# A change to a kernel

A Trainium2 kernel in raw Bass. Each change is traced through the code before it is run; then its result is given, and at the end why.

## The inputs

From the reference program:

~~~python
D_MODEL = 1024
BATCH = 1
SEQ = 512
DEPTH = 1
DEC_BATCH = 8
DEC_SEQ = 8
PAST_LEN = 4096
PAGE_SIZE = 128
EPS = 1e-6
D_FF = ((8 * D_MODEL // 3 + 127) // 128) * 128
GLA_WIDTH = D_MODEL // 2
GLA_HEADS = 4
GLA_DV = GLA_WIDTH // GLA_HEADS
GLA_DK = GLA_DV // 2
GLA_QK_WIDTH = GLA_HEADS * GLA_DK
GLA_GATE_RANK = 16
GLA_TAU = 16.0
GLA_CHUNK = 16
S5_WIDTH = D_MODEL - GLA_WIDTH
S5_P = 16
S5_GROUPS = S5_WIDTH // S5_P
S5_N = 64
S5_DT_MIN = 0.001
S5_DT_MAX = 0.1
MIX_WIDTH = GLA_WIDTH + S5_WIDTH
CROSS_HEADS = 4
CROSS_DH = D_MODEL // CROSS_HEADS
MEM_LEN = 256
IN_SIZES = (GLA_QK_WIDTH, GLA_QK_WIDTH, GLA_WIDTH, GLA_GATE_RANK, GLA_WIDTH, S5_WIDTH)
IN_WIDTH = sum(IN_SIZES)
SPLIT_POINTS = tuple(int(s) for s in np.cumsum(IN_SIZES)[:-1])
kernel_name = "hymba_gla_s5_macaron_decode_step"
~~~

The reference program's inputs, by name, type and shape:

~~~text
x_prompt: float32 [1, 512, 1024]
x_sample: float32 [8, 8, 1024]
state_gla: float32 [1, 8, 4, 64, 128]
state_s5_re: float32 [1, 8, 32, 64]
state_s5_im: float32 [1, 8, 32, 64]
cache_mem_k: float32 [1, 8, 256, 4, 256]
cache_mem_v: float32 [1, 8, 256, 4, 256]
mem_prompt: float32 [1, 256, 1024]
g_ffn1: float32 [1, 1024]
w_ffn1_gu: float32 [1, 1024, 5632]
w_ffn1_down: float32 [1, 2816, 1024]
g_mix: float32 [1, 1024]
w_in: float32 [1, 1024, 2064]
w_gla_gate: float32 [1, 16, 256]
b_gla_gate: float32 [1, 256]
g_gla_out: float32 [1, 128]
s5_lambda_re: float32 [1, 32, 64]
s5_lambda_im: float32 [1, 32, 64]
s5_log_dt: float32 [1, 32]
s5_b_re: float32 [1, 32, 64, 16]
s5_b_im: float32 [1, 32, 64, 16]
s5_c_re: float32 [1, 32, 16, 64]
s5_c_im: float32 [1, 32, 16, 64]
s5_d: float32 [1, 32, 16]
s5_w_glu: float32 [1, 32, 16, 16]
s5_b_glu: float32 [1, 32, 16]
w_out: float32 [1, 1024, 1024]
g_cross: float32 [1, 1024]
g_mem: float32 [1, 1024]
w_cq: float32 [1, 1024, 1024]
w_ckv: float32 [1, 1024, 2048]
w_co: float32 [1, 1024, 1024]
g_ffn2: float32 [1, 1024]
w_ffn2_gu: float32 [1, 1024, 5632]
w_ffn2_down: float32 [1, 2816, 1024]
g_final: float32 [1024]
~~~

## The kernel

This version passes the check below. Parts that the changes do not touch are left out, as marked.

~~~python
import math
from contextlib import ExitStack
import concourse.bass as bass
from concourse import mybir
F32 = mybir.dt.float32
F32R = mybir.dt.float32r
I32 = mybir.dt.int32
ALU = mybir.AluOpType
ACT = mybir.ActivationFunctionType
AX = mybir.AxisListType.X
P = 128
D = 1024
KD = D // P
TP, NB, BT = 512, 8, 8
TS = NB * BT
T = TP + TS
TH = T // 2
NT = (T + P - 1) // P
# ... lines 19 to 24 left out
CH = 64
# ... lines 26 to 32 left out
CD = 256
# ... lines 34 to 39 left out
C_ID, C_SCAN, C_MASK, C_CHUNK, C_BATCH = 0, P, P + T, P + T + 7 * CH, P + T + 7 * CH + C5P
C_END = C_BATCH + NB
G_FFN1, G_MIX, G_CROSS, G_FFN2, G_FINAL, G_MEM = range(6)
def hymba_kernel(nc, A, O, consts):
    with ExitStack() as ctx:
# ... lines 45 to 50 left out
        def S(name):
            if name not in sems:
                sems[name] = ctx.enter_context(nc.semaphore(name))
            return sems[name]
        cst = sb("cst", [P, C_END])
        ident = cst[:, C_ID:C_ID + P]
# ... lines 57 to 60 left out
        mean_d, mean_dv = sb("mean_d", [P, P]), sb("mean_dv", [P, P])
        gains = sb("gains", [P, 6, KD])
        eps = sb("eps", [P, 1])
# ... lines 64 to 66 left out
        xh = sb("xh", [P, KD, T], F32R)
        xl = sb("xl", [P, KD, T], F32R)
# ... lines 69 to 75 left out
        sq = sb("sq", [P, 2, T])
        R = sb("R", [P, T])
        gua = sb("gua", [P, 3, T])
        gs, us, act = (gua[:, i, :] for i in range(3))
        mst = sb("mst", [P, 6])
# ... lines 81 to 95 left out
        def bank(b, *dims, at=0, rows=P):
            n = 1
            for d in dims:
                n *= d
            v = PS[0:rows, :, :].rearrange("p b n -> p (b n)")[:, b * 512 + at:b * 512 + at + n]
            if len(dims) == 1:
                return v
            names = "abcd"[:len(dims)]
            return v.rearrange(f"p ({' '.join(names)}) -> p {' '.join(names)}",
                               **{k: d for k, d in zip(names[1:], dims[1:])})
# ... lines 106 to 141 left out
        x0s = view(AR, 4160, NB, G)
        dd = AR[0:P5, 4416:4416 + G]
        prep = AR[:, 4448:5120]
        WT = view(AR, 5120, G, L5, P5)
        Kt = AR[0:P5, 5120:9216].rearrange("p (g j) -> p g j", g=G)
# ... lines 147 to 152 stand in the diff
        UT = AR[0:C5, 8 * T:8 * T + 4096].rearrange("p (g s q) -> p g s q", g=G, s=L5)
        zin = view(Hs, 0, G, C5P)
        zz = view(Hs, 2048, G, C5P)
        dw_buf = [view(Hs, 8192 + 512 * i, 448) for i in range(2)]
        Y2 = Hs[0:C5, 0:4096].rearrange("p (t j) -> p t j", t=L5)
# ... lines 158 to 161 left out
        sig, sog = view(MM, 1280, T), gs
# ... lines 163 to 165 left out
        KVN = view(MM, 4096, 2, 2 * D)
        mh = view(ARr, 8 * T, KD, M)
        ml = view(ARr, 0, KD, M)
        mnat = view(MM, 2048, 2, D)
        msq = view(MM, 0, D)
# ... lines 171 to 173 left out
        KB = [view(Hs, 2048 * i, 2, D) for i in range(4)]
        KB += [view(Xs, 4096, 2, D), view(Xs, 6144, 2, D), KB[0], KB[1]]
        VB = [KB[2], KB[3], KB[4], KB[5], view(MM, 0, 2, D), view(MM, 2048, 2, D), view(AR, 2048, 2, D), KB[4]]
# ... lines 177 to 184 left out
        PTz = view(AR, 0, 2, H, NB, 4 * BT)
        ROWS = dict(prompt=(1, 2, 4, 5), decode=(3, 6))
        EXPS = dict(prompt=(4, 8, 12, 17), decode=(13, 18))
        TURNS = dict(prompt=(1, 2, 3, 5), decode=(4, 6))
        yy = PR[:, 0:8, :]
# ... lines 190 to 197 stand in the diff
            at = cols
            if len(cols) == 3:
                c0, c1, step = cols
                at = [(i // 2) * step + (c0, c1)[i % 2] for i in range(nblk)]
            groups.append(dict(kind=kind, src=src, n=nblk, K=K, row0=row0, at=at, n0=n0, **kw))
        def ffn(which):
            f0 = 0
            for i, nf in enumerate(FGROUPS):
                add("gu", A[f"w_ffn{which}_gu"], 2 * nf, KD, 0, (f0 * P, F + f0 * P, P), f0=f0 + (which - 1) * FT)
                add("down", A[f"w_ffn{which}_down"], KD, nf, f0 * P, (0, P, 2 * P),
# ... lines 208 to 210 left out
        add("proj", A["w_in"], 8, KD, 0, [D + RANK + (4 + i) * P for i in range(4)] + [i * P for i in range(4)])
        add("proj", A["w_in"], 8, KD, 0, [(4 + i) * P for i in range(4)] + [D + RANK + i * P for i in range(4)])
        add("kv", A["w_ckv"], 16, KD, 0, (0, P, 2 * P))
        add("down", A["w_out"], KD, KD, 0, (0, P, 2 * P), norm=2, half=False)
        add("q", A["w_cq"], KD, KD, 0, (0, P, 2 * P))
        add("down", A["w_co"], KD, KD, 0, (0, P, 2 * P), norm=3, half=False)
        ffn(2)
        W_IN, KV, W_OUT, W_Q, W_O, FFN2 = 6, 8, 9, 10, 11, 12
        blocks = [(g, i) for g in groups for i in range(g["n"])]
# ... lines 220 to 226 stand in the diff
        mm_done = S("mm_done")
        ps_free = S("ps_free")
        sq_ready, acc_ready = S("sq_ready"), S("acc_ready")
        x_hi, x_lo = S("x_hi"), S("x_lo")
        acc_zero = S("acc_zero")
        ss, rt, r_ready = S("ss"), S("rt"), S("r_ready")
        g_scaled, g_act, u_scaled, hid, hid_hi, hid_lo = (S(n) for n in (
            "g_scaled", "g_act", "u_scaled", "hid", "hid_hi", "hid_lo"))
# ... lines 235 to 249 left out
        def _(e):
            def load_x(k):
                e.dma_start(xin[:, 0:4, k * P:(k + 2) * P],
                            A["x_prompt"][0, :, k * P:(k + 2) * P].rearrange("(n p) d -> p n d", p=P)).then_inc(kb_in[k // 2], 16)
            def parameters(i):
                with nc.allow_non_contiguous_dma(reason="16-column rows of w_in, small parameters"):
                    if i == 1:
                        for a in range(2):
                            e.dma_start(nat2[0:G, 0, a * 64:(a + 1) * 64], A["s5_lambda_re"][0]).then_inc(S("d_s5"), 16)
                            e.dma_start(nat2[0:G, 1, a * 64:(a + 1) * 64], A["s5_lambda_im"][0]).then_inc(S("d_s5"), 16)
                        e.dma_start(sm[:, 0, :], A["s5_log_dt"].broadcast_to([P, G])).then_inc(S("d_s5"), 16)
                    if 2 <= i <= 3:
# ... lines 262 to 265 left out
                        e.dma_start(nat[:, :, 64 * a:64 * a + 64],
                                    A[("s5_c_re", "s5_c_im")[a]][0].rearrange("(j g) p n -> (g p) j n", j=4)).then_inc(S("d_s5"), 16)
                    if i == 4:
                        e.dma_start(dd, A["s5_d"][0].rearrange("g p -> p g")).then_inc(S("d_s5"), 16)
                        for a, nm in enumerate(("state_s5_re", "state_s5_im")):
                            part = A[nm][0].rearrange("(j b) g n -> (b g) j n", j=2)
                            e.dma_start(x0n[:, :, 64 * a:64 * a + 64], part).then_inc(S("x0n_in"), 16)
                            e.dma_start(x0sn[:, :, 64 * (1 - a):64 * (1 - a) + 64], part).then_inc(S("x0n_in"), 16)
                    if i == 5:
                        e.dma_start(wzg, A["w_in"][0, :, D:D + RANK].rearrange("(k p) r -> p k r", p=P)).then_inc(S("wzg_in"), 16)
                        e.dma_start(wgate[0:RANK, :], A["w_gla_gate"][0]).then_inc(S("d_gla"), 16)
                        e.dma_start(bgate, A["b_gla_gate"][0].rearrange("(f p) -> p f", p=P)).then_inc(S("d_gla"), 16)
                        e.dma_start(ggla, A["g_gla_out"][0].rearrange("(p a) -> p a", a=1)).then_inc(S("d_gla"), 16)
                        e.dma_start(bglu, A["s5_b_glu"][0].rearrange("(j g) p -> (g p) j", j=4)).then_inc(S("glu_in"), 16)
            def load(n):
                g, i = blocks[n]
                K, col = g["K"], g["at"][i]
                if n >= 4:
                    e.wait_ge(w_lo, n - 1)
# ... lines 285 to 303 stand in the diff
                kv_src = A["cache_mem_k" if n < NB else "cache_mem_v"][0, n % NB]
# ... lines 305 to 310 stand in the diff
                if n % 2:
                    parameters((n - 3) // 2)
                s0 = 2 * (n - groups[W_IN]["n0"] - 5)
                if 0 <= s0 < L5:
                    e.wait_ge(S("tt_zero"), 1)
# ... lines 316 to 318 left out
                if n == groups[KV]["n0"] + 5:
                    e.wait_ge(mm_done, groups[KV]["n0"] + 2)
                    for f in range(2):
                        e.dma_start(S0[:, f, :, :], A["state_gla"][0, :, 2 * f:2 * f + 2].rearrange("b q d e -> (q d) b e")).then_inc(S("s0_in"), 16)
# ... lines 323 to 346 left out
            for n in range(groups[W_O]["n0"] + 4, len(blocks)):
                load(n)
# ... lines 349 to 353 left out
            e.wait_ge(y_out, 16 * NT)
        @block.gpsimd
        def _(e):
            e.memset(mean_d[:], 1.0 / D).then_inc(s_const, 1)
            e.memset(mean_dv[:], 1.0 / DV).then_inc(s_const, 1)
            e.memset(eps[:], EPS).then_inc(s_const, 1)
# ... lines 360 to 374 stand in the diff
            def own(ins):
                mark(ins, "pool_own")
            def mul(o, a, b):
                own(TTT(o, a, b, ALU.mult))
            def poly(o, x, coeffs):
                own(TSC(o, x, coeffs[0], coeffs[1], ALU.mult, ALU.add))
                for c in coeffs[2:]:
                    mul(o, o, x)
                    own(TSC(o, o, c, None, ALU.add))
            def exp(o, x, k, pw):
                own(TSC(x, x, 88.0, -87.0, ALU.min, ALU.max))
                own(TSC(k, x, 1.4426950408889634, ROUND, ALU.mult, ALU.add))
                own(TSC(k, k, -ROUND, None, ALU.add))
                for part in (LN2_HI, LN2_LO):
                    own(TSC(pw, k, -part, None, ALU.mult))
                    own(TTT(x, x, pw, ALU.add))
                poly(o, x, [1.0 / math.factorial(i) for i in range(8, -1, -1)])
                own(TSC(k, k, 127.0, 8388608.0, ALU.add, ALU.mult))
# ... lines 393 to 405 left out
            def s5_parameters():
                dt, dr, th, mag, r8, sn, cs, lr, li, t0, t1, t2, fr, fi = (sm[:, i, :] for i in range(14))
                e.wait_ge(S("prep_in"), 9)
# ... lines 409 to 476 left out
                own(TTT(s1[0:64], s1[0:64], t8[0:64], ALU.subtract))
                own(TTT(s1[64:128], s1[64:128], t8[64:128], ALU.add))
                def double():
# ... lines 480 to 483 left out
                    own(TSC(t2, t2, -0.5, 1.5, ALU.mult, ALU.add))
# ... lines 485 to 490 left out
                for w in (1, 2, 4, 8, 16, 32):
                    times(tc[:, :, w:2 * w], sg[:, :, w:2 * w], tc[:, :, 0:w], sg[:, :, 0:w], wide(cs, w), wide(sn, w),
                          view(AR, 0, G, w), view(AR, 2048, G, w))
                    if w < 32:
# ... lines 495 to 501 stand in the diff
            e.memset(TT, 0.0).then_inc(S("tt_zero"), 1)
            e.wait_ge(ps_free, groups[W_IN]["n0"] + 8)
            mark(TSC(PR[:, 4:6, :], PR[:, 4:6, :], DK ** -0.5, None, ALU.mult), "q_ok")
            e.wait_ge(S("cst_in"), 48)
# ... lines 506 to 519 left out
            sums(2)
            e.wait_ge(mm_done, groups[W_Q]["n0"] + 2)
            own(e.memset(qz, 0.0))
            e.wait_ge(ps_free, groups[W_O]["n0"] + 2)
# ... lines 524 to 528 left out
            e.memset(PTz, 0.0).then_inc(S("ptz_zero"), 1)
            sums(3)
            sums(4)
        @block.tensor
        def _(e):
# ... lines 534 to 542 stand in the diff
                    if ready:
# ... lines 544 to 550 stand in the diff
                        inside[0]()
                    if each:
                        each(i)
                last.then_inc(mm_done, 1)
# ... lines 555 to 597 stand in the diff
                    last = e.transpose(bank(5, P, at=j * P), nat[:, j, :], ident)
                last.then_inc(S("c_mm"), 1)
                e.wait_ge(S("x0n_in"), 64)
                for j in range(2):
                    e.transpose(bank(6, P, at=j * P), x0n[:, j, :], ident)
                    last = e.transpose(bank(6, P, at=256 + j * P), x0sn[:, j, :], ident)
                last.then_inc(S("x0_mm"), 1)
            def s5_matrices():
                e.wait_ge(S("wt_ok"), 1)
                e.wait_ge(S("ca_ok"), 1)
                for r in range(8):
# ... lines 609 to 611 left out
                    for j in range(4):
                        last = e.transpose(bank(4 + r % 2, P, at=j * P), WT[:, 4 * r + j, :, :].rearrange("p s q -> p (s q)"), ident)
                    last.then_inc(S("win_mm"), 1)
                    for j in range(4):
                        g = 4 * r + j
                        last = mm(bank(6 + r % 2, P, at=j * P, rows=P5), Bb[:, g, :],
# ... lines 618 to 642 left out
            def turn_u(s):
                if s == 0:
                    e.wait_ge(ps_free, groups[W_IN]["n0"] + 6)
# ... lines 646 to 694 left out
            def turn_z(s):
                if s == 0:
# ... lines 697 to 700 left out
                    e.transpose(bank(6, P, at=2 * P, rows=G), sm[:, 14, :], ident).then_inc(S("s1_mm"), 1)
# ... lines 702 to 706 left out
            def turn_v(j):
                if j == 0:
                    e.wait_ge(ps_free, groups[W_IN + 1]["n0"] + 6)
# ... lines 710 to 720 left out
            def glu(f):
                if f == 0:
# ... lines 723 to 725 left out
                    e.wait_ge(S("vtok_ok"), NT)
# ... lines 727 to 764 left out
            for b in range(16):
                dense(n0 + b, b % 2, KD, xh, xl, ready=(x_lo, 8) if b == 0 else None,
                      inside=(lambda: rms(1), KD - 3) if b == 0 else None, each=lambda i: beside(b, i))
            def heads(f):
                return ((2 * f, 0), (2 * f + 1, DK))
            def level(r):
                if r == 0:
                    e.wait_ge(S("q_ok"), 1)
                    e.wait_ge(S("memx_lo"), KD)
                    e.wait_ge(ps_free, groups[KV]["n0"] + 2)
# ... lines 775 to 812 left out
            def chunk_states(f):
                e.wait_ge(S("ktok_ok"), NT)
# ... lines 815 to 905 left out
            def mix_half(b, half):
                n = n0 + b
                e.wait_ge(w_lo, n + 3)
                e.wait_ge(ps_free, n + 1)
# ... lines 910 to 935 left out
            e.wait_ge(ps_free, n0 + 3)
            for i in range(2, groups[W_Q]["n"]):
                dense(n0 + i, i % 2, KD, xh, xl, each=turn_kv if i == 2 else None)
            def prompt_scores(j):
                if j:
                    e.wait_ge(S("exp_ok"), EXPS["prompt"][j - 1])
                else:
                    e.wait_ge(ps_free, groups[W_O]["n0"] + 2)
# ... lines 944 to 965 left out
            def turn_keys(b):
                e.wait_ge(kb_in[b % 4], 16 * (b // 4 + 2))
# ... lines 968 to 993 left out
            def decode_values(c):
                e.wait_ge(S("pt_ok"), TURNS["decode"][c])
                for b in range(4 * c, 4 * c + 4):
                    e.wait_ge(kb_in[b % 4], 16 * (b // 4 + 4))
# ... lines 998 to 1047 left out
            def turn_out(j, k0, k1):
                w = min(P, T - j * P)
                for k in range(k0, k1):
                    e.wait_ge(S("yy_ok"), k + 1)
                    last = e.transpose(bank(YB[j], P, at=k * P, rows=w), yy[:, k, j * P:j * P + w], ident)
                return last
            e.wait_ge(ss, 4)
            e.wait_ge(r_ready, 4)
            turn_out(0, 0, KD - 1)
# ... lines 1057 to 1063 stand in the diff
            for j in range(3):
                turn_out(j, KD - 1, KD).then_inc(S("y_tr"), 1)
            for j in range(3, NT):
                e.wait_ge(S("yo_d" if j == 3 else "yo_a"), 1)
                turn_out(j, 0, KD).then_inc(S("y_tr"), 1)
        @block.scalar
        def _(e):
            mark = Mark(e)
            def conv(n):
                if n >= len(blocks):
                    return
                K = blocks[n][0]["K"]
                e.wait_ge(raw_in[n % 4], 16 * (n // 4 + 1))
                e.wait_ge(mm_done, n + 1)
                e.activation(wh[:, n % 2, 0:K * P], raw[:, n % 4, 0:K * P], ACT.Copy).then_inc(w_hi, 1)
            def group(gi, body, hook=None):
                g = groups[gi]
                for i in range(g["n"]):
# ... lines 1082 to 1094 stand in the diff
                e.activation(sq[:, par, :], chunk(h, k), ACT.Square).then_inc(sq_ready, 1)
                if m == 4:
                    e.activation(chunk(yy, k), chunk(h, k), ACT.Copy,
                                 scale=gains[:, G_FINAL, bass.ds(k, 1)]).then_inc(S("yy_ok"), 1)
            def rms(m):
                e.wait_ge(ss, m + 1)
                mark(e.activation(R[:], bank(4, T), ACT.Ln, bias=eps[:]), "act_own")
                e.activation(R[:], R[:], ACT.Exp, scale=-0.5).then_inc(rt, 1)
            def ffn(gi, m):
                for i in range(len(FGROUPS)):
                    g, d = groups[gi + 2 * i], groups[gi + 2 * i + 1]
                    def hidden(i, n, par, g=g):
                        if par == 0:
                            e.wait_ge(g_scaled, i + (g["f0"] + 1))
                            e.activation(act[:], gs[:], ACT.Silu).then_inc(g_act, 1)
                        else:
                            e.wait_ge(hid, i + (g["f0"] + 1))
                            e.activation(chunk(yh, i), us[:], ACT.Copy).then_inc(hid_hi, 1)
                    def down(i, n, par, d=d):
# ... lines 1114 to 1138 stand in the diff
                e.activation(Win[:, 4 * r:4 * r + 4, :], bank(4 + r % 2, 4, P), ACT.Copy).then_inc(S("win_ok"), 1)
            def cross(r):
                n = min(G, 7 * r + 7) - 7 * r
                e.wait_ge(S("d_mm"), r + 1)
                if r >= 2:
                    e.wait_ge(S("d_ok"), r - 1)
                d, dw = bank(4 + r % 4, n, C5), dw_buf[r % 2][:, 0:n * C5P].rearrange("p (g c) -> p g c", g=n)
                for a in (0, 64):
                    e.activation(dw[64 - a:128 - a], d[a:a + 64, :, 0:C5P], ACT.Copy).then_inc(S("dw_ok"), 1)
            def swap(half):
                gg = slice(16 * half, 16 * half + 16)
                e.wait_ge(S("scan_ok"), 1)
                e.activation(zin[0:64, gg, :], zz[64:128, gg, :], ACT.Copy).then_inc(S("swap_a"), 1)
# ... lines 1152 to 1156 left out
            def beside(b):
                if b == 4:
                    e.wait_ge(S("tt_in"), 16 * L5)
                    for s in range(0, L5, 2):
                        e.wait_ge(S("ut_mm"), s + 1)
                        e.activation(UT[:, :, s, :], bank(4 + s % 4, G, P5, rows=C5), ACT.Copy).then_inc(S("ut_ok"), 1)
                elif b == 5:
                    for r in (1, 3):
                        e.wait_ge(S("u2_mm"), r + 1)
                        e.activation(u2[:, 7 * r:7 * r + 7, :], bank(4 + r, 7, C5), ACT.Copy).then_inc(S("u2_a"), 1)
# ... lines 1167 to 1172 left out
                elif b == 8:
                    with nc.allow_non_contiguous_dma(reason="16 columns a row"):
                        e.wait_ge(S("tt_zero"), 2)
                        for gi in range(8):
                            e.dma_start(wglu[16 * gi:16 * gi + 16, :, 16 * gi:16 * gi + 16],
                                        A["s5_w_glu"][0].rearrange("(j g) p q -> g p j q", j=4)[gi]).then_inc(S("glu_in"), 16)
# ... lines 1179 to 1192 left out
                elif b == 12:
                    e.wait_ge(S("y_mm"), 8)
                    e.dma_start(mnat, A["mem_prompt"][0].rearrange("(j p) d -> p j d", p=P)).then_inc(S("mem_in"), 16)
                    for s, tiles, part in ((0, (), ()), (2, (0, 1), ()), (4, (2, 3), (0,)), (6, (4,), (1,))):
                        e.wait_ge(S("zt_mm"), s + 1)
                        e.activation(zT[:, :, s::L5], bank(4, 4, C5), ACT.Copy).then_inc(S("zt_a"), 1)
                        for j in tiles:
                            w = H * DV if j < 4 else 2 * DV
                            e.wait_ge(S("vtok_mm"), j + 1)
                            e.activation(vtok[:, j, 0:w], bank(6 + j % 2, w), ACT.Copy).then_inc(S("vtok_ok"), 1)
# ... lines 1203 to 1205 left out
                    e.activation(mst[:, 2:4], mst[:, 0:2], ACT.Sqrt, bias=eps[:], scale=1.0 / D).then_inc(S("mrt"), 1)
                elif b == 13:
                    for f in range(4):
# ... lines 1209 to 1214 left out
                        e.activation(yh[:, 4 + f, :], sog, ACT.Copy).then_inc(S("mix_hi"), 1)
                elif b == 14:
                    for q in range(KD):
                        e.wait_ge(S("memt_mm"), q + 1)
                        e.activation(mh[:, q, :], bank(4 + q % 2, M), ACT.Copy, scale=gains[:, G_MEM, q:q + 1]).then_inc(S("memx_hi"), 1)
# ... lines 1220 to 1225 left out
            def gated(i):
                if i == 0:
                    e.wait_ge(S("sp_ok"), 1)
                    e.activation(zb, zt, ACT.Exp, scale=1.0 / TAU).then_inc(S("a_ok"), 1)
# ... lines 1230 to 1232 left out
                elif i == 7:
                    for j in range(NT):
                        w = 2 * P if j < 4 else P
                        e.wait_ge(S("ktok_mm"), j + 1)
                        e.activation(ktok[:, j, 0:w], bank(6 + j % 2, w), ACT.Copy).then_inc(S("ktok_ok"), 1)
                elif i == 8:
                    e.wait_ge(S("ktok_ok"), NT)
# ... lines 1240 to 1242 left out
                elif i == 11:
                    for m, B in enumerate((4, 0, 2, 1, 3)):
                        part = slice(4 * B, min(4 * B + 4, 18))
                        e.wait_ge(S("o_mm"), m + 1)
                        e.activation(osq[:, part, :], bank(1 if B == 4 else 4 + B, part.stop - part.start, DV), ACT.Square).then_inc(S("osq_ok"), 1)
                elif i == 12:
                    e.wait_ge(S("oms_ok"), 1)
                    mark(e.activation(oroot, oms, ACT.Ln, bias=eps[:]), "act_own")
                    e.activation(oroot, oroot, ACT.Exp, scale=-0.5).then_inc(S("ort"), 1)
                elif i in (14, 15):
                    for m in range(2 * i - 28, 2 * i - 26):
                        hd = (0, 2, 1, 3)[m]
                        e.wait_ge(S("og_ok"), m + 2)
                        e.activation(yh[:, hd, :], og[:, hd, :], ACT.Copy).then_inc(S("mix_hi"), 1)
            n0 = groups[KV]["n0"]
            e.wait_ge(ps_free, n0 + 2)
            for i in range(16):
                conv(n0 + i + 2)
                e.activation(KVT[:, i, :], bank(2 * (i % 2), M), ACT.Copy).then_inc(ps_free, 1)
                gated(i)
            def norm2(i, n, par):
# ... lines 1264 to 1271 left out
                e.wait_ge(ps_free, n + 3)
                norm_in(2, i, par)
            group(W_OUT, norm2)
            def keep_memory(i, n, par):
                if n == groups[W_Q]["n0"] + 3:
                    e.wait_ge(S("nat_ok"), 8)
                    for j in range(2):
                        for a, nm in enumerate(("mem_k", "mem_v")):
                            e.dma_start(O[nm][0, 0, j * P:(j + 1) * P].rearrange("m h d -> m (h d)"),
                                        KVN[:, j, a * D:(a + 1) * D]).then_inc(kv_out, 16)
            group(W_Q, keep_memory, hook=lambda: rms(2))
            def softmax(r):
# ... lines 1284 to 1286 left out
                for hd in range(H):
                    e.activation(pp[:, hd, :], bank(0, H, M)[:, hd, :], ACT.Exp, bias=att[:, 4 + hd:5 + hd],
                                 scale=CD ** -0.5, accum_out=att[:, 8 + hd:9 + hd]).then_inc(S("exp_ok"), 1)
            def softmax_decode(c):
                e.wait_ge(S("mx_ok"), ROWS["decode"][c])
                e.activation(ppd[:, c, :], bank(7, M, at=c * M), ACT.Exp, bias=attd[:, 4 + c:5 + c],
                             scale=CD ** -0.5, accum_out=attd[:, 8 + c:9 + c]).then_inc(S("exp_ok"), 1)
            def keep_keys(b):
                if b >= 2:
                    e.wait_ge(S("ssm_mm"), b - 1)
                for hd in (0, 2):
                    q = 4 * b + hd
                    e.wait_ge(S("kbt_mm"), q + 1)
                    e.activation(KBT[b % 2][hd].rearrange("p f m -> p (f m)"), bank(4 + q % 3, 512), ACT.Copy).then_inc(S("kbt_a"), 1)
            def values_high(f):
# ... lines 1302 to 1304 left out
                e.activation(yh[:, f, 0:TP], bank(4 + f % 2, TP), ACT.Copy).then_inc(S("pv_hi"), 1)
# ... lines 1306 to 1322 left out
            def decode_high(c):
                e.wait_ge(S("ost_mm"), c + 1)
                e.activation(yh[:, :, TP + 32 * c:TP + 32 * c + 32].rearrange("p (h f) t -> p f h t", f=2),
                             bank(2 + c, 2, H, 32), ACT.Copy).then_inc(S("pvs_hi"), 1)
# ... lines 1327 to 1330 left out
            def norm3(i, n, par):
                e.wait_ge(ps_free, n + 3)
# ... lines 1333 to 1336 left out
            e.wait_ge(ss, 5)
            mark(e.activation(yst[:, 0, :], bank(2, NT), ACT.Ln, bias=eps[:]), "act_own")
            e.activation(yst[:, 0, :], yst[:, 0, :], ACT.Exp, scale=-0.5).then_inc(rt, 1)
            for j in (1, 3):
                e.wait_ge(S("yst_ok"), 1)
                e.wait_ge(S("y_tr"), j + 1)
                e.activation(yo[:, j, :], bank(YB[j], D), ACT.Copy, scale=yst[:, 0, j:j + 1]).then_inc(S("yo_a"), 1)
# ... lines 1344 to 1346 left out
        def _(e):
            mark = Mark(e)
            TTT, TSC, STT, CP = e.tensor_tensor, e.tensor_scalar, e.scalar_tensor_tensor, e.tensor_copy
            def own(ins):
                mark(ins, "dve_own")
            def conv(n):
                if n >= len(blocks):
                    return
                K = blocks[n][0]["K"]
                e.wait_ge(w_hi, n + 1)
                TTT(wl[:, n % 2, 0:K * P], raw[:, n % 4, 0:K * P], wh[:, n % 2, 0:K * P].bitcast(F32), ALU.subtract).then_inc(w_lo, 1)
            def group(gi, body, hook=None, after=None):
                g = groups[gi]
                for i in range(g["n"]):
                    n = g["n0"] + i
                    if hook and i == 0:
                        if not gi:
                            conv(2)
                        hook()
                        if gi:
# ... lines 1367 to 1373 stand in the diff
            def halves(b):
                return PS[:, b:b + 2, 0:TH]
            def two(ap):
                return ap.rearrange("p (a t) -> p a t", a=2)
            def norm_in(m, i, par):
                k = i * 2 + par
                if m < 4:
                    e.wait_ge(x_hi, i * 2 + (8 * m + par + 1))
                    STT(chunk(xl, k), chunk(h, k), gains[:, gain_of[m], bass.ds(k, 1)], chunk(xh, k).bitcast(F32),
                        ALU.mult, ALU.subtract).then_inc(x_lo, 1)
            def inverse(root, square, tmp, name):
                own(e.reciprocal(root, root))
                newton(root, square, tmp, name)
            def newton(root, square, tmp, name):
                own(STT(tmp, root, -0.5, root, ALU.mult, ALU.mult))
# ... lines 1389 to 1394 stand in the diff
                def body(i, n, par):
                    k = i * 2 + par
                    hk = chunk(h, k)
                    STT(two(hk), halves(2 * par), 0.5 if g["half"] else 1.0, two(hk), ALU.mult, ALU.add).then_inc(ps_free, 1)
                return body
            def normed(g):
                def after(i, n, par):
                    e.wait_ge(ps_free, n + 3)
                    norm_in(g["norm"], i, par)
                return after if g["norm"] is not None else None
            def down_group(gi, hook=None):
                group(gi, down(groups[gi]), hook=hook, after=normed(groups[gi]))
            def ffn(gi, m):
                for i in range(len(FGROUPS)):
# ... lines 1409 to 1415 stand in the diff
                            TTT(two(us[:]), halves(2), two(R[:]), ALU.mult).then_inc(ps_free, 1)
                            e.wait_ge(ps_free, n + 3)
                            e.wait_ge(g_act, i + (g["f0"] + 1))
                            TTT(us[:], us[:], act[:], ALU.mult).then_inc(hid, 1)
                    def hidden_low(i, n, par, g=g):
                        if par:
                            e.wait_ge(hid, i + (g["f0"] + 1))
                            e.wait_ge(hid_hi, i + (g["f0"] + 1))
                            TTT(chunk(yl, i), us[:], chunk(yh, i).bitcast(F32), ALU.subtract).then_inc(hid_lo, 1)
                    group(gi + 2 * i, hidden, hook=(lambda: rms(m)) if i == 0 else None, after=hidden_low)
                    if gi == 0 and i == 0:
                        s5_turned()
                    down_group(gi + 2 * i + 1)
            def s5_turned():
                e.wait_ge(S("lam_mm"), 2)
                mark(CP(sm[:, 7:9, :], bank(4, 2, G)), "prep_in")
                own(TTT(sm[:, 12:14, :], sm[:, 7:9, :], sm[:, 7:9, :], ALU.mult))
                own(TTT(sm[:, 14, :], sm[:, 12, :], sm[:, 13, :], ALU.add))
                mark(e.reciprocal(sm[:, 14, :], sm[:, 14, :]), "prep_in")
                e.wait_ge(S("c_mm"), 1)
                cc = bank(5, G, P5)
                mark(CP(cU[0:64], cc[0:64]), "prep_in")
                mark(TSC(cU[64:128], cc[64:128], -1.0, None, ALU.mult), "prep_in")
                mark(TSC(cV[0:64], cc[64:128], -1.0, None, ALU.mult), "prep_in")
                mark(TSC(cV[64:128], cc[0:64], -1.0, None, ALU.mult), "prep_in")
# ... lines 1441 to 1464 stand in the diff
                mark(CP(Kt[:, 4 * r:4 * r + 4, :], bank(6 + r % 2, 4, P, rows=P5)), "kt_ok")
            own(TTT(ktmp, ident[0:P5, None, 0:P5].broadcast_to([P5, G, P5]), dd[:, :, None].broadcast_to([P5, G, P5]), ALU.mult))
            mark(TTT(Kt[:, :, 0:P5], Kt[:, :, 0:P5], ktmp, ALU.add), "ktd_ok")
            e.wait_ge(S("wzg_in"), 16)
            mark(TTT(wzg, wzg, gains[:, G_MIX, :][:, :, None].broadcast_to([P, KD, RANK]), ALU.mult), "wzg_ok")
            def proj(f0, scales):
                def body(i, n, par):
                    f = i * 2 + (f0 + par)
                    TTT(two(chunk(PR, f)), halves(2 * par), two(R[:]), ALU.mult).then_inc(ps_free, 1)
# ... lines 1474 to 1493 left out
            def beside(b):
                if b == 3:
                    e.wait_ge(S("cst_in"), 48)
                    e.wait_ge(S("zg_mm"), 1)
                    mark(TTT(two(zg[0:RANK, :]), PS[0:RANK, 6:8, 0:TH], two(R[0:RANK, :]), ALU.mult), "zg_ok")
                elif b == 4:
                    e.wait_ge(S("tt_in"), 16 * L5)
                    for s in range(1, L5, 2):
                        e.wait_ge(S("ut_mm"), s + 1)
                        CP(UT[:, :, s, :], bank(4 + s % 4, G, P5, rows=C5)).then_inc(S("ut_v"), 1)
# ... lines 1504 to 1547 left out
                elif b == 14:
                    for k in range(KD):
                        e.wait_ge(S("memx_hi"), k + 1)
                        STT(ml[:, k, :], bank(4 + k % 2, M), gains[:, G_MEM, k:k + 1], mh[:, k, :].bitcast(F32),
                            ALU.mult, ALU.subtract).then_inc(S("memx_lo"), 1)
# ... lines 1553 to 1579 left out
            for b in range(16):
# ... lines 1581 to 1585 left out
                TTT(two(PR[:, b, :]), halves(2 * (b % 2)), two(R[:]), ALU.mult).then_inc(ps_free, 1)
# ... lines 1587 to 1614 left out
            def split_mix(m):
                hd = (0, 2, 1, 3)[m]
                e.wait_ge(S("mix_hi"), 5 + m)
                TTT(yl[:, hd, :], og[:, hd, :], yh[:, hd, :].bitcast(F32), ALU.subtract).then_inc(S("mix_ok"), 1)
            def gated_outputs(hh):
                if hh == 0:
                    e.wait_ge(S("rs_ok"), H)
                    e.wait_ge(S("ot_mm"), 1)
                    STT(og[:, :, TP:T], bank(3, H, TS), ggla[:, 0:1], PR[:, 12:16, TP:T], ALU.mult, ALU.mult).then_inc(S("og_ok"), 1)
                for m in (2 * hh, 2 * hh + 1):
                    hd = (0, 2, 1, 3)[m]
                    e.wait_ge(S("ot_mm"), m + 2)
                    STT(og[:, hd, 0:TP], bank(4 + m, TP), ggla[:, 0:1], PR[:, 12 + hd, 0:TP], ALU.mult, ALU.mult).then_inc(S("og_ok"), 1)
# ... lines 1628 to 1659 left out
            def sample_states(k):
                e.wait_ge(S("kvs_mm"), 1)
                f, b0 = k // 2, (k % 2) * 4
# ... lines 1663 to 1666 left out
            for i in range(KD):
                n = n0 + i
                e.wait_ge(mm_done, n + 3)
                if i == 0:
                    e.wait_ge(ps_free, n + 2)
                STT(two(h[:, i, :]), halves(2 * (n % 2)), 1.0, two(h[:, i, :]), ALU.mult, ALU.add).then_inc(ps_free, 1)
# ... lines 1673 to 1675 left out
                e.wait_ge(ps_free, n + 3)
                norm_in(2, i // 2, i % 2)
            def proj(f0):
                def body(i, n, par):
                    f = i * 2 + (f0 + par)
                    TTT(two(chunk(PR, f)), halves(2 * par), two(R[:]), ALU.mult).then_inc(ps_free, 1)
# ... lines 1682 to 1716 left out
            def keep_keys(b):
                if b >= 2:
                    e.wait_ge(S("ssm_mm"), b - 1)
                for hd in (1, 3):
                    q = 4 * b + hd
                    e.wait_ge(S("kbt_mm"), q + 1)
                    CP(KBT[b % 2][hd].rearrange("p f m -> p (f m)"), bank(4 + q % 3, 512)).then_inc(S("kbt_v"), 1)
# ... lines 1724 to 1798 left out
def kernel(**inputs):
# ... lines 1800 to 1804 left out
    arrays, A, O = {}, {}, {}
    for name in _INS:
        a = _np.ascontiguousarray(inputs[name])
        arrays[f"in_{name}"] = a
        A[name] = nc.dram_tensor(f"in_{name}", a.shape, _mybir.dt.from_np(a.dtype), kind="ExternalInput").ap()
    c = constants()
    arrays["in_constants"] = c
    consts = nc.dram_tensor("in_constants", c.shape, _mybir.dt.float32, kind="ExternalInput").ap()
    for name, shape in _OUTS:
        O[name] = nc.dram_tensor(f"out_{name}", shape, _mybir.dt.float32, kind="ExternalOutput").ap()
# ... lines 1815 to 1817 left out
~~~

## The check

Each version is built for the chip and then run in the instruction-level simulator with its race detector on. The run must end, and the outputs must be finite and agree with the reference within bounds. A version can fail by a data race, a semaphore race, a deadlock, NaN or inf, wrong values, a read of memory that it has not written, or a refusal by the build. The simulator fills memory that was never written with NaN and refuses most reads of bytes that still belong to an earlier tile. The race detector takes semaphore waits and drains, with what follows from them, as order. Queue order serves between TensorE's matmuls and transposes, except in the row-tile case below; on another engine it does not order a compute instruction's write after an earlier compute instruction's read, whatever the distance. It also counts as data races, when nothing orders them, two engines on one PSUM bank and 32-partition quadrant, reads included; two matmuls from different row tiles of one tiling mode into one bank and quadrant; and two Pool instructions in which different Q7 cores both read or both write the same 16 partitions, the cores being counted from each operand's start partition. A wait on an engine's compute instruction covers its earlier compute instructions. Most reads of SBUF or PSUM bytes last written under another tensor's name are refused, padding included.

## Change 1, to the kernel above

~~~diff
--- before.py
+++ after.py
@@ -147,6 +147,7 @@
         ktmp = AR[0:P5, 0:G * P5].rearrange("p (g q) -> p g q", g=G)
         nat = view(MM, 5120, 4, P)
         nat2 = view(MM, 5632, 4, P)
+        gnat = nat2[0:6 * KD, 2, :]
         x0n = view(MM, 6144, 2, P)
         x0sn = view(MM, 6400, 2, P)
         u2 = view(AR, 0, G, C5)
@@ -190,8 +191,9 @@
         YB = (4, 6, 0, 4, 6)
         yo = view(MM, 0, NT, D)
         yst = view(MM, NT * D, 3, NT)
+        xsq = gua.rearrange("p i t -> p (i t)")[:, 0:D]
+        xdiag = sq[:, 0, :]
         xin = view(MM, 0, NT, D)
-        gnat = us[0:6 * KD, 0:P]
         groups = []
         def add(kind, src, nblk, K, row0, cols, **kw):
             n0 = sum(g["n"] for g in groups)
@@ -220,7 +222,8 @@
         gain_of = {0: G_FFN1, 1: G_MIX, 2: G_CROSS, 3: G_FFN2, 4: G_FINAL}
         s_load, s_const = S("s_load"), S("s_const")
         kb_in = [S(f"kb_in{i}") for i in range(4)]
-        s_x, x_ev = S("s_x"), S("x_ev")
+        s_x = S("s_x")
+        x_ev = [S("x_ev_a"), S("x_ev_v")]
         raw_in = [S(f"raw_in{i}") for i in range(4)]
         w_hi = S("w_hi")
         w_lo = S("w_lo")
@@ -285,19 +288,20 @@
                 e.dma_start(raw[:, n % 4, 0:K * P].rearrange("p (k n) -> p k n", k=K),
                             g["src"][0, g["row0"]:g["row0"] + K * P, col:col + P].rearrange("(k p) n -> p k n", p=P)
                             ).then_inc(raw_in[n % 4], 16)
+            e.dma_start(gnat[0:KD, :], A["g_ffn1"][0].rearrange("(k p) -> k p", p=P)).then_inc(s_load, 16)
             e.dma_start(ident, consts[:, C_ID:C_ID + P]).then_inc(S("mem_in"), 16)
             e.dma_start(xin[0:TS, 4, :], A["x_sample"].rearrange("b t d -> (b t) d")).then_inc(s_x, 16)
             load_x(0)
             load(0)
             load_x(2)
             load_x(4)
-            load(1)
             load_x(6)
-            e.dma_start(cst[:, C_SCAN:C_BATCH], consts[:, C_SCAN:C_BATCH]).then_inc(S("cst_in"), 16)
-            for a in (0, TS):
-                e.dma_start(cst[a:a + TS, C_BATCH:C_END], consts[0:TS, C_BATCH:C_END]).then_inc(S("cst_in"), 16)
-            load(2)
-            load(3)
+            for n in range(1, 4):
+                load(n)
+            def load_masks():
+                e.dma_start(cst[:, C_SCAN:C_BATCH], consts[:, C_SCAN:C_BATCH]).then_inc(S("cst_in"), 16)
+                for a in (0, TS):
+                    e.dma_start(cst[a:a + TS, C_BATCH:C_END], consts[0:TS, C_BATCH:C_END]).then_inc(S("cst_in"), 16)
             def load_cache(n):
                 if n >= 4:
                     e.wait_ge(kb_in[n % 4], 16 * (n // 4 + 1))
@@ -305,6 +309,8 @@
                 e.dma_start((KB + VB)[n], kv_src.rearrange("(j p) h d -> p j (h d)", p=P)).then_inc(kb_in[n % 4], 16)
             for n in range(4, groups[W_O]["n0"] + 4):
                 load(n)
+                if n == 20:
+                    load_masks()
                 if n - groups[W_Q]["n0"] in (2, 4, 6, 8):
                     e.wait_ge(mm_done, groups[W_Q]["n0"] + 2)
                     load_cache((n - groups[W_Q]["n0"]) // 2 - 1)
@@ -360,15 +366,15 @@
             e.memset(one[:], 1.0).then_inc(s_const, 1)
             e.memset(acc[:, T:], 0.0).then_inc(s_const, 1)
             def sums(m):
-                if m:
-                    e.wait_ge(ss, m)
-                    e.wait_ge(acc_ready, 8 * m)
+                if m > 1:
+                    e.wait_ge(acc_ready, 8 * (m - 1))
+                e.wait_ge(ss, m)
                 e.memset(acc[:, 0:T], 0.0).then_inc(acc_zero, 1)
-                e.wait_ge(acc_zero, m + 1)
+                e.wait_ge(acc_zero, m)
                 for k in range(KD):
-                    e.wait_ge(sq_ready, 8 * m + k + 1)
-                    if 8 * m + k:
-                        e.wait_ge(acc_ready, 8 * m + k)
+                    e.wait_ge(sq_ready, 8 * (m - 1) + k + 1)
+                    if 8 * (m - 1) + k:
+                        e.wait_ge(acc_ready, 8 * (m - 1) + k)
                     e.tensor_tensor(acc[:, 0:T], acc[:, 0:T], sq[:, k % 2, :], ALU.add).then_inc(acc_ready, 1)
             mark = Mark(e)
             TTT, TSC = e.tensor_tensor, e.tensor_scalar
@@ -495,7 +501,6 @@
                         double()
                 own(TSC(sg[64:128], sg[64:128], -1.0, None, ALU.mult))
                 e.sem_inc(S("tables_ok"), 1)
-            sums(0)
             s5_parameters()
             sums(1)
             e.wait_ge(mm_done, groups[W_IN]["n0"] + 2)
@@ -534,9 +539,11 @@
             mark = Mark(e)
             def mm(out, lhsT, rhs, start=True, stop=True, **kw):
                 return e.matmul(out, lhsT, rhs, start=start, stop=stop, **kw)
-            def dense(n, par, K, xa, xb, width=TH, parts=2, ready=None, inside=None, each=None):
+            def dense(n, par, K, xa, xb, width=TH, parts=2, ready=None, inside=None, each=None, ahead=False):
                 e.wait_ge(w_lo, n + 3)
-                e.wait_ge(ps_free, n + 1)
+                if not ahead:
+                    e.wait_ge(ps_free, n + 1)
+                b0 = 6 if ahead else 2 * par
                 last = None
                 for i in range(K):
                     k = i
@@ -544,7 +551,7 @@
                         e.wait_ge(ready[0], ready[1] + i + 1)
                     for wi, (w, x) in enumerate(((wh, xa), (wh, xb), (wl, xa))):
                         for j in range(parts):
-                            last = mm(bank(2 * par + j, width), w[:, par, k * P:(k + 1) * P],
+                            last = mm(bank(b0 + j, width), w[:, par, k * P:(k + 1) * P],
                                       x[:, k, j * width:(j + 1) * width],
                                       start=(i == 0 and wi == 0), stop=(i == K - 1 and wi == 2))
                     if inside and i == inside[1]:
@@ -555,43 +562,54 @@
             def dense_group(gi, xa, xb, ready=None, in_first=None, **kw):
                 g = groups[gi]
                 first = 0
-                if ready or in_first:
-                    first = 1
-                    if gi == 0:
-                        dense(0, 0, KD, xa, xb, ready=ready, each=turn_next)
-                        dense(1, 1, KD, xa, xb, inside=(in_first, 1))
-                    else:
-                        dense(g["n0"], 0, g["K"], xa, xb, ready=ready, inside=in_first and (in_first, KD - 3), **kw)
-                        dense(g["n0"] + 1, 1, g["K"], xa, xb, **kw)
-                for i in range(2 * first, g["n"]):
+                if gi == 0:
+                    first = 3
+                    dense(0, 0, KD, xa, xb, ready=ready, each=turn_next)
+                    e.wait_ge(x_ev[0], 4)
+                    e.wait_ge(x_ev[1], 4)
+                    dense(1, 1, KD, xa, xb, inside=(row_squares, KD - 2))
+                    dense(2, 0, KD, xa, xb, ahead=True)
+                elif ready or in_first:
+                    first = 2
+                    dense(g["n0"], 0, g["K"], xa, xb, ready=ready, inside=in_first and (in_first, KD - 3), **kw)
+                    dense(g["n0"] + 1, 1, g["K"], xa, xb, **kw)
+                for i in range(first, g["n"]):
                     dense(g["n0"] + i, i % 2, g["K"], xa, xb, **kw)
             def mean_squares(src, mean, b):
                 mm(bank(b, 512), mean[:], src[:, 0:512])
                 return mm(bank(b + 1, T - 512), mean[:], src[:, 512:T])
             def rms(m):
-                e.wait_ge(acc_ready, 8 * (m + 1))
+                e.wait_ge(acc_ready, 8 * m)
                 mean_squares(acc, mean_d, 4).then_inc(ss, 1)
+            def row_squares():
+                for j in range(NT):
+                    w = min(P, T - j * P)
+                    e.wait_ge(S("xdiag_ok"), j + 1)
+                    last = mm(bank(4, w, at=j * P), mean_d[0:w, :], xdiag[0:w, j * P:j * P + w])
+                last.then_inc(ss, 1)
             e.wait_ge(S("mem_in"), 16)
             e.wait_ge(s_const, 5)
-            e.wait_ge(s_load, 6 * 16)
-            e.transpose(bank(1, 6 * KD), gnat, ident[0:6 * KD, 0:6 * KD]).then_inc(S("lam_mm"), 1)
+            e.wait_ge(s_load, 16)
+            e.transpose(bank(1, KD), gnat[0:KD, :], ident[0:KD, 0:KD]).then_inc(S("lam_mm"), 1)
             e.wait_ge(s_x, 16)
             def turn_x(k):
                 e.wait_ge(kb_in[k // 2], 16)
                 if k >= 3:
-                    e.wait_ge(x_ev, k - 2)
+                    e.wait_ge(x_ev[(k - 3) % 2], (k - 3) // 2 + 1)
                 for j in range(NT):
                     w = min(P, T - j * P)
                     last = e.transpose(bank(2 + 2 * (k % 3), w, at=j * P), xin[0:w, j, k * P:(k + 1) * P],
                                        ident[0:w, 0:w])
                 last.then_inc(S("x_tr"), 1)
             def turn_next(i):
-                if i + 3 < KD:
-                    turn_x(i + 3)
-            for k in range(3):
+                if i + 4 < KD:
+                    turn_x(i + 4)
+            for k in range(4):
                 turn_x(k)
             def s5_turn():
                 e.wait_ge(S("d_s5"), 16 * 12)
+                e.wait_ge(s_load, 6 * 16)
+                e.transpose(bank(7, 6 * KD), gnat, ident[0:6 * KD, 0:6 * KD])
                 e.transpose(bank(4, G), nat2[0:G, 0, :], ident[0:G, 0:G])
                 e.transpose(bank(4, G, at=G), nat2[0:G, 1, :], ident[0:G, 0:G]).then_inc(S("lam_mm"), 1)
                 for j in range(4):
@@ -1057,7 +1075,7 @@
             turn_out(1, 0, KD - 1)
             e.wait_ge(ps_free, groups[-1]["n0"] + groups[-1]["n"] + 2)
             turn_out(2, 0, KD - 1)
-            e.wait_ge(acc_ready, 8 * 5)
+            e.wait_ge(acc_ready, 8 * 4)
             for j in range(NT):
                 last = mm(bank(2, 1, at=j), acc[:, j * P:(j + 1) * P], mean_d[:, 0:1])
             last.then_inc(ss, 1)
@@ -1082,13 +1100,18 @@
                     n = g["n0"] + i
                     if hook and i == 0 and gi:
                         hook()
-                    conv(n + 2)
-                    if hook and i == 0 and not gi:
+                    if n != 1:
+                        conv(n + 2)
+                    if n == 0:
                         hook()
+                        conv(3)
                     body(i // 2, n, i % 2)
             def norm_in(m, i, par):
-                e.wait_ge(acc_ready, i * 2 + (8 * m + par - 1))
                 k = i * 2 + par
+                if 8 * (m - 1) + k > 1:
+                    e.wait_ge(acc_ready, 8 * (m - 1) + k - 1)
+                if m == 1 and k == 0:
+                    e.wait_ge(S("prep_in"), 10)
                 if m < 4:
                     e.activation(chunk(xh, k), chunk(h, k), ACT.Copy,
                                  scale=gains[:, gain_of[m], bass.ds(k, 1)]).then_inc(x_hi, 1)
@@ -1114,25 +1137,39 @@
                         if d["norm"] is not None:
                             e.wait_ge(ps_free, n + 3)
                             norm_in(d["norm"], i, par)
-                    group(gi + 2 * i, hidden, hook=(lambda: rms(m)) if i == 0 else None)
+                    group(gi + 2 * i, hidden, hook=(lambda: first_norm(m)) if i == 0 else None)
                     group(gi + 2 * i + 1, down)
-            def nothing(i, n, par):
-                pass
+            def row_squares(j):
+                w = min(P, T - j * P)
+                mark(e.activation(xsq[0:w, :], xin[0:w, j, :], ACT.Square, accum_out=mst[0:w, j:j + 1]), "xsq_ok")
+            def first_norm(m):
+                if m == 0:
+                    for j in (3, 4):
+                        row_squares(j)
+                rms(m)
+            e.wait_ge(s_const, 5)
+            mark(e.activation(mst[:, 5:6], eps[:], ACT.Copy), "act_own")
             for i, name in enumerate(("g_ffn1", "g_mix", "g_cross", "g_ffn2", "g_final", "g_mem")):
+                if i == 0:
+                    continue
                 g = A[name] if name == "g_final" else A[name][0]
                 e.dma_start(gnat[KD * i:KD * i + KD, :], g.rearrange("(k p) -> k p", p=P)).then_inc(s_load, 16)
             e.wait_ge(S("prep_in"), 1)
-            e.wait_ge(s_const, 5)
             for k in range(KD):
-                e.wait_ge(x_ev, k + 1)
-                e.activation(xh[:, k, :], h[:, k, :], ACT.Copy, scale=gains[:, G_FFN1, k:k + 1]).then_inc(x_hi, 1)
-                if k >= 2:
-                    e.wait_ge(acc_ready, k - 1)
-                e.activation(sq[:, k % 2, :], h[:, k, :], ACT.Square).then_inc(sq_ready, 1)
+                xt = bank(2 + 2 * (k % 3), T)
+                e.wait_ge(S("x_tr"), k + 1)
+                e.activation(xh[:, k, :], xt, ACT.Copy, scale=gains[:, G_FFN1, k:k + 1]).then_inc(x_hi, 1)
+                if k % 2 == 0:
+                    e.activation(h[:, k, :], xt, ACT.Copy).then_inc(x_ev[0], 1)
                 if k == 0:
                     conv(0)
-                if k == 5:
+                if k == 6:
                     conv(1)
+            for i in range(4):
+                e.wait_ge(kb_in[i], 16)
+            e.wait_ge(s_x, 16)
+            for j in range(3):
+                row_squares(j)
             ffn(0, 0)
             for r in range(8):
                 e.wait_ge(S("win_mm"), r + 1)
@@ -1367,7 +1404,9 @@
                             conv(n + 2)
                     e.wait_ge(mm_done, n + 3)
                     body(i // 2, n, i % 2)
-                    if not (hook and i == 0):
+                    if n == 0:
+                        conv(3)
+                    elif not (hook and i == 0) and n != 1:
                         conv(n + 2)
                     if after:
                         after(i // 2, n, i % 2)
@@ -1389,6 +1428,11 @@
                 own(STT(tmp, square, EPS, tmp, ALU.add, ALU.mult))
                 mark(STT(root, tmp, 1.5, root, ALU.add, ALU.mult), name)
             def rms(m):
+                if m == 0:
+                    for j in range(NT):
+                        w = min(P, T - j * P)
+                        e.wait_ge(S("xsq_ok"), j + 1)
+                        TSC(xdiag[0:w, j * P:j * P + w], ident[0:w, 0:w], mst[0:w, j:j + 1], None, ALU.mult).then_inc(S("xdiag_ok"), 1)
                 e.wait_ge(rt, m + 1)
                 newton(R[:], bank(4, T), gs[:], "r_ready")
             def down(g):
@@ -1409,7 +1453,7 @@
                     g = groups[gi + 2 * i]
                     def hidden(i, n, par, g=g):
                         if par == 0:
-                            TTT(two(gs[:]), halves(0), two(R[:]), ALU.mult).then_inc(g_scaled, 1)
+                            TTT(two(gs[:]), halves(6 if n == 2 else 0), two(R[:]), ALU.mult).then_inc(g_scaled, 1)
                             e.wait_ge(g_scaled, i + (g["f0"] + 1))
                             e.sem_inc(ps_free, 1)
                         else:
@@ -1441,24 +1485,25 @@
                 e.wait_ge(S("x0_mm"), 1)
                 mark(CP(x0, bank(6, NB, G)), "prep_in")
                 mark(CP(x0s, bank(6, NB, G, at=256)), "prep_in")
+                mark(CP(gains[:, 1:, :].rearrange("p i k -> p (i k)"), bank(7, 5 * KD, at=KD)), "prep_in")
             e.sem_inc(w_lo, 2)
             e.sem_inc(mm_done, 2)
             e.sem_inc(ps_free, 2)
             e.wait_ge(S("lam_mm"), 1)
-            mark(CP(gains[:].rearrange("p i k -> p (i k)"), bank(1, 6 * KD)), "prep_in")
-            def x_low(k):
+            mark(CP(gains[:, G_FFN1, :], bank(1, KD)), "prep_in")
+            for k in range(KD):
+                xt = bank(2 + 2 * (k % 3), T)
+                if k % 2 == 0:
+                    e.wait_ge(x_ev[0], k // 2 + 1)
                 e.wait_ge(x_hi, k + 1)
-                STT(xl[:, k, :], h[:, k, :], gains[:, G_FFN1, k:k + 1], xh[:, k, :].bitcast(F32), ALU.mult, ALU.subtract).then_inc(x_lo, 1)
-            for k in range(KD):
-                e.wait_ge(S("x_tr"), k + 1)
-                mark(CP(h[:, k, :], bank(2 + 2 * (k % 3), T)), "x_ev")
-                if k:
-                    x_low(k - 1)
-                if k == 1:
+                STT(xl[:, k, :], h[:, k, :] if k % 2 == 0 else xt, gains[:, G_FFN1, k:k + 1], xh[:, k, :].bitcast(F32),
+                    ALU.mult, ALU.subtract).then_inc(x_lo, 1)
+                if k % 2:
+                    CP(h[:, k, :], xt).then_inc(x_ev[1], 1)
+                if k == 0:
                     conv(0)
                 if k == 6:
                     conv(1)
-            x_low(KD - 1)
             ffn(0, 0)
             for r in range(8):
                 e.wait_ge(S("kt_mm"), r + 1)
~~~

### Trace

1. Hunks in order.
 - `gnat` moves from `us` to `nat2[0:48, 2, :]` (MM columns 5888 to 6015, rows 0-47).
 - New views: `xsq` over the first 1024 columns of `gua`, `xdiag` over `sq[:, 0, :]`.
 - `x_ev` becomes two semaphores, one for ACT and one for DVE.
 - Sync: new DMA of g_ffn1 into `gnat[0:8]` on `s_load`. Loads are reordered, and `load_masks` moves to n == 20.
 - Pool: `sums(0)` is gone and the counts of `acc_zero`, `sq_ready` and `acc_ready` shift by one norm.
 - PE: `ahead` puts block 2 in banks 6/7. `row_squares` writes banks 4/5. The first `s_load` wait is 16 and a later one is 96. The transpose into bank 1 shrinks to 8 rows, and a 48-row transpose into bank 7 is added.
 - ACT: five gain DMAs on `s_load`, row squares, evacuation of even chunks, conv order.
 - DVE: `xdiag`, evacuation of odd chunks, gains 1..5 from bank 7, `halves(6)` for n == 2.

2. Placement of `gnat`. `xin` ends at MM column 5120, `nat` covers 5120-5631, and `nat2` slots 0 and 1 hold the lambdas. Slot 2 starts at 5632 + 256 = 5888 and `x0n` begins at 6144. No printed line writes slot 2 otherwise through `nat2`. `d_s5` counts 12: five at i == 1, one `dd`, two C loads, and four in omitted lines. Those omitted destinations are not guessed at. The bytes are in MM.

3. Semaphore `s_load`. Who increments it?
 - Sync: `e.dma_start(gnat[0:KD, :], A["g_ffn1"]...).then_inc(s_load, 16)`, its first DMA.
 - ACT: for i = 1..5, `e.dma_start(gnat[KD * i:...]).then_inc(s_load, 16)`, five more, total 96.
 PE waits `e.wait_ge(s_load, 16)` and then reads `gnat[0:KD, :]`. Is anything holding the ACT DMAs back until that wait has passed? ACT before the loop has `e.wait_ge(s_const, 5)` (Pool memsets) and `mark(..., "act_own")`. The wait on `prep_in` >= 1, which descends from PE's `lam_mm`, stands after the loop. So the ACT DMAs can be in flight together with the sync one.

4. Following the number. The value 16 can come from the sync DMA alone, from the ACT DMA of g_mix alone, or from a mix, for example 9 engine completions of one and 7 of the other. The Trainium skill, in its DMA page, says each participating engine posts its own +1, that two DMAs in flight on one semaphore can satisfy a wait before the first has fully landed, and that nothing orders DMAs across engines. Do PE's other waits cover it? `mem_in` >= 16 is the `ident` DMA, issued on sync after the gain DMA. Issue order on that queue is not completion order, by the same page. `s_const` >= 5 is Pool's. Neither settles which DMA meets the `s_load` wait. The old wait was `6 * 16`, all the increments, and had no such ambiguity. The wait for 16 is therefore one that different increments can meet.

5. Does the passing code share `mem_in` in a like way? The second increment of it, for `mnat`, is issued by ACT at b == 12 after `y_mm` >= 8, long after PE's wait for 16. That case is ordered; `s_load` is not.

6. PSUM of the start. Chunks use banks 2, 4, 6 in turn. `turn_x(3)` into bank 2 waits `x_ev[0]` >= 1: ACT's `h` copy of k = 0, which follows its `xh` read. DVE at k = 0 reads `h`, not the bank. `turn_x(4)` into bank 4 waits `x_ev[1]` >= 1: DVE's copy at k = 1, which comes after `x_hi` >= 2 covers ACT's read. `turn_x(7)`: `x_ev[0]` >= 3 is k = 4, bank 4, correct. Both waits of 4 before block 1 free bank 2 (k = 6) and bank 4 (k = 7). Banks 6/7 were last used by k = 5, covered as well.

7. `row_squares` on PE: j = 4 gives column 512, bank 5, width 64. `mean_d[0:w]` with w = 64 matches `xdiag[0:64]`. The diagonal times 1/D broadcasts each row's sum to all partitions, so the value is the mean square. `TSC` with `mst[0:w, j:j+1]` takes a [P,1] scalar, legal on DVE.

8. `xsq` spans `gs` and 448 columns of `us`. DVE's first write of `gs` is in `newton`, after `rt` >= 1, which ACT gives after all five squares. `xdiag` is read by PE before `ss` 1, and ACT writes `sq[:, 0]` only after waiting on it. These close.

9. Could the conv order block? ACT at n = 0: conv(2) needs `mm_done` 3 (block 0). Then come squares 3 and 4, then `ss` 1 from inside block 1. PE's block 1 needs `w_lo` 4, given by conv(1) before `ffn`. DVE does conv(2), then `xdiag`, then waits `rt`. conv(3) needs `mm_done` 4, after block 1 ends. Block 2 needs `w_lo` 5, from conv(2). No cycle.

10. Block 2 in banks 6/7: DVE reads `halves(6)` when n == 2. Block 4 waits `ps_free` 5, so block 2 is evacuated first.

11. Counts: `acc_ready` goes to 32 for m = 1..4 and the tail waits `8 * 4`. `ss` reaches 5. `norm_in` for m = 1, k = 2 waits `acc_ready` 1, the reader of `sq[0]`. `prep_in`: 1 + 2 + 4 + 2 + 1 = 10, matching ACT's wait of 10 before G_MIX is read. Pool's wait of 9 still covers `x0s`.

12. Ranking. The only fault found is the `s_load` wait of 16. It sits at the very start of PE's stream, on every schedule, because six increments from two issuing engines are unordered with it. The forecast is that the race detector reports the semaphore race first, with a data race as the nearer alternative.

Verdict before the run: it fails with a semaphore race (chance of passing: 10 in 100).

### Result

The version failed with a semaphore race.

~~~text
SemaphoreRace: PE (I-1311) waits for semaphore $100 s_load >= 16, which can be met by SP (I-52) (incremented it to 16) and also by Activation (I-11966) (incremented it to 48): on hardware the wait may pass after either.
~~~

## Trying a fix

Steps 3 and 4 found this: PE's wait `s_load` >= 16 is met by SP's g_ffn1 DMA (16) or by increments of Activation's gain DMAs, one of which the message shows reaching 48. The g_ffn1 DMA needs its own semaphore, leaving `s_load` with five DMAs, or 80.

~~~diff
--- before.py
+++ after.py
@@ -289,5 +289,5 @@
                             g["src"][0, g["row0"]:g["row0"] + K * P, col:col + P].rearrange("(k p) n -> p k n", p=P)
                             ).then_inc(raw_in[n % 4], 16)
-            e.dma_start(gnat[0:KD, :], A["g_ffn1"][0].rearrange("(k p) -> k p", p=P)).then_inc(s_load, 16)
+            e.dma_start(gnat[0:KD, :], A["g_ffn1"][0].rearrange("(k p) -> k p", p=P)).then_inc(S("g1_in"), 16)
             e.dma_start(ident, consts[:, C_ID:C_ID + P]).then_inc(S("mem_in"), 16)
             e.dma_start(xin[0:TS, 4, :], A["x_sample"].rearrange("b t d -> (b t) d")).then_inc(s_x, 16)
@@ -590,5 +590,5 @@
             e.wait_ge(S("mem_in"), 16)
             e.wait_ge(s_const, 5)
-            e.wait_ge(s_load, 16)
+            e.wait_ge(S("g1_in"), 16)
             e.transpose(bank(1, KD), gnat[0:KD, :], ident[0:KD, 0:KD]).then_inc(S("lam_mm"), 1)
             e.wait_ge(s_x, 16)
@@ -609,5 +609,5 @@
             def s5_turn():
                 e.wait_ge(S("d_s5"), 16 * 12)
-                e.wait_ge(s_load, 6 * 16)
+                e.wait_ge(s_load, 5 * 16)
                 e.transpose(bank(7, 6 * KD), gnat, ident[0:6 * KD, 0:6 * KD])
                 e.transpose(bank(4, G), nat2[0:G, 0, :], ident[0:G, 0:G])
~~~

Only one DMA raises `g1_in`, so 16 proves that `gnat[0:KD]` has landed. The later wait for 80 takes every increment of `s_load`, and PE has by then also passed the `g1_in` wait, so all 48 rows are covered. The patch adds one semaphore. A left-out wait on `s_load` for 96 would now block, though none is likely. The larger risk is a second fault in the reordered start or in left-out lines that this race hid. Chance of passing: 79 in 100.

The patched version passed the check.

The patched version passes, which confirms that `s_load` >= 16 was the only fault the check found; it was not run on a chip. The patch cures the fault: `g1_in` counts one DMA and `s_load` the other five. It gives up no overlap and keeps the early g_ffn1 load. That no left-out line waits for more than 80 on `s_load` rests on the run having ended, not on printed code. The three hunks were tested only together.

## Why change 1 failed

A wait for part of a semaphore's total proves one transfer only if no other transfer can supply that part. The rule is in the message. The Trainium skill's DMA page gives the hazard behind it: DMAs in flight on one semaphore can fill a count early.

Before the change `6 * 16` awaited the full total.

The trace in hindsight. The forecast before the change's run was right. Steps 3 and 4 decided it by listing who increments `s_load` and finding nothing that holds ACT's DMAs back.

Step 4 has one false example: "9 engine completions of one and 7 of the other". Each gain DMA has 8 rows on both sides, so by the skill page k = 8: at most 8 engines complete, and the sequencer writes the other 8 at once. Two such DMAs just issued can already show 16, which makes the hazard worse.

The recounts in steps 6, 9 and 11 hold, `prep_in` 10 and `acc_ready` 32 among them. The patched version leaves those parts unchanged, and its pass settles them for the checker. Step 2 left the omitted `d_s5` destinations open; the same pass covers them.

To carry over. When one DMA is split off from a group to be awaited early, check whether the group's other DMAs, from whichever engine they are issued, still increment the semaphore of that smaller wait. A partial count on a shared semaphore says which transfer landed only if every increment that it leaves out is ordered after the wait or after the increments that it counts.
